# A change to a kernel

A Trainium2 kernel in raw Bass. Each change is traced through the code before it is run; then its result is given, and at the end why.

## The inputs

From the reference program:

~~~python
D_MODEL = 2048
BATCH = 1
SEQ = 512
DEPTH = 2
N_MIXERS = 4
MIX_WIDTH = D_MODEL
GROUP_WIDTH = MIX_WIDTH // N_MIXERS
HEAD_DIM = 128
N_HEADS = GROUP_WIDTH // HEAD_DIM
GLA_DK = HEAD_DIM // 2
GLA_DV = HEAD_DIM
GLA_RANK = 16
GLA_GATE_NORM = 16.0
GLA_CHUNK = 64
SWA_KV_HEADS = N_HEADS // 2
SWA_WINDOW = 128
DIFF_DQK = HEAD_DIM // 2
DIFF_BLOCK = 128
GDN_CONV = 4
GDN_CHUNK = 64
NORM_EPS = 1e-6
PROJ_SIZES = (
    N_HEADS * GLA_DK, N_HEADS * GLA_DK, N_HEADS * GLA_DV, GLA_RANK, GROUP_WIDTH,
    N_HEADS * HEAD_DIM, SWA_KV_HEADS * HEAD_DIM, SWA_KV_HEADS * HEAD_DIM, GROUP_WIDTH,
    N_HEADS * 2 * DIFF_DQK, N_HEADS * 2 * DIFF_DQK, N_HEADS * HEAD_DIM, GROUP_WIDTH,
    3 * GROUP_WIDTH, N_HEADS, N_HEADS, GROUP_WIDTH,
)
PROJ_WIDTH = 7192
kernel_name = "hybrid_parallel_heads_gla_swa_diff_gdn"
_drawn_inputs = setup_inputs
def setup_inputs(seed: int = 0) -> dict:
    key = jax.random.key(seed)
    ks = jax.random.split(key, 20)
    f32 = jnp.float32
    nrm = lambda k, shape: jax.random.normal(k, shape, f32)
    dt = jnp.exp(jax.random.uniform(ks[17], (DEPTH, N_HEADS), f32) * (math.log(0.1) - math.log(0.001)) + math.log(0.001))
    return {
        'x': nrm(ks[0], (BATCH, SEQ, D_MODEL)),
        'norm_g': 1.0 + 0.02 * nrm(ks[1], (DEPTH, D_MODEL)),
        'w_in': nrm(ks[2], (DEPTH, D_MODEL, PROJ_WIDTH)) * D_MODEL ** -0.5,
        'w_out': nrm(ks[3], (DEPTH, MIX_WIDTH, D_MODEL)) * MIX_WIDTH ** -0.5,
        'gla_w_lr2': nrm(ks[4], (DEPTH, GLA_RANK, N_HEADS * GLA_DK)) * GLA_RANK ** -0.5,
        'gla_b_lr2': 0.1 * nrm(ks[5], (DEPTH, N_HEADS * GLA_DK)),
        'gla_norm_g': 1.0 + 0.02 * nrm(ks[6], (DEPTH, GLA_DV)),
        'swa_q_norm_g': 1.0 + 0.02 * nrm(ks[7], (DEPTH, HEAD_DIM)),
        'swa_k_norm_g': 1.0 + 0.02 * nrm(ks[8], (DEPTH, HEAD_DIM)),
        'swa_sinks': nrm(ks[9], (DEPTH, N_HEADS)),
        'diff_q_norm_g': 1.0 + 0.02 * nrm(ks[10], (DEPTH, DIFF_DQK)),
        'diff_k_norm_g': 1.0 + 0.02 * nrm(ks[11], (DEPTH, DIFF_DQK)),
        'diff_lambda': 0.1 * nrm(ks[12], (DEPTH, 4, DIFF_DQK)),
        'diff_subln_g': 1.0 + 0.02 * nrm(ks[13], (DEPTH, HEAD_DIM)),
        'gdn_conv_w': nrm(ks[14], (DEPTH, GDN_CONV, 3 * GROUP_WIDTH)) * GDN_CONV ** -0.5,
        'gdn_A_log': jnp.log(jax.random.uniform(ks[15], (DEPTH, N_HEADS), f32, 1.0, 16.0)),
        'gdn_dt_bias': dt + jnp.log(-jnp.expm1(-dt)),
        'gdn_norm_g': 1.0 + 0.02 * nrm(ks[16], (DEPTH, HEAD_DIM)),
    }
def setup_inputs(seed=0):
    import zlib
    import numpy as np
    out = dict(_drawn_inputs(seed))
    spreads = {}
    factors = {'gla_b_lr2': 3.2,
     'gla_norm_g': 6.782,
     'swa_q_norm_g': 8.0,
     'swa_k_norm_g': 8.0,
     'diff_q_norm_g': 8.0,
     'diff_k_norm_g': 8.0,
     'diff_lambda': 4.35,
     'diff_subln_g': 8.0,
     'gdn_norm_g': 7.168,
     'swa_sinks': 64.0}
    for name, (base, spread) in spreads.items():
        noise = np.random.default_rng([zlib.crc32(name.encode()), seed]).standard_normal(out[name].shape)
        drawn = base * np.exp(spread * noise) if base else spread * noise
        out[name] = __import__('jax').numpy.asarray(drawn.astype(out[name].dtype))
    for name, factor in factors.items():
        out[name] = (out[name] * factor).astype(out[name].dtype)
    return out
~~~

## The kernel

This version passes the check below. Parts that the changes do not touch are left out, as marked.

~~~python
import math
from contextlib import ExitStack
import concourse.bass as bass
import numpy as np
from concourse import mybir
F32 = mybir.dt.float32
F32R = mybir.dt.float32r
U8 = mybir.dt.uint8
ALU = mybir.AluOpType
ACT = mybir.ActivationFunctionType
AX = mybir.AxisListType
P = 128
DEPTH, SEQ, D_MODEL = 2, 512, 2048
TILES = SEQ // P
KT = D_MODEL // P
GW = 512
HEADS, HD, DK = 4, 128, 64
# ... lines 18 to 47 left out
PC = dict(norm=0, y=16, gq_b=32, gk_b=33, gq_c=34, gk_c=35, conv=36)
# ... lines 49 to 55 left out
    def __init__(self, sem, steps, before=0):
        self.sem, self.steps, self.before = sem, steps, before
# ... lines 58 to 60 left out
    def at(self, layer, step):
        return layer * len(self.steps) + (self.before + self.place[step])
    def before_layer(self, layer):
        return layer * len(self.steps) + self.before
    def one(self, step):
        assert self.steps[self.given % len(self.steps)] == step, (self.steps[self.given % len(self.steps)], step)
        self.given += 1
        return 1
# ... lines 69 to 86 left out
def gdn_act():
    out = []
    for u in TWOS:
        a, b = 2 * u, 2 * u + 1
        out += [f"{t}.{x}" for t in (a, b) for x in "sqk ex lnk rk irk".split()]
        out += [f"{t}.cut{i}" for t in (a, b) for i in range(P // BLK)] + ([f"{t}.gate" for t in T] if u == 0 else [])
        if u:
            out += [f"{a-1}.lno", f"{a-1}.ro"]
        out += [f"u{u}.y", f"u{u}.y7", f"u{u}.tt0", f"{a}.sqq", f"u{u}.tt2", f"{b}.sqq", f"{a}.sqo", f"{a}.lno", f"{a}.ro", f"{b}.sqo"]
    return out + [f"{TILES-1}.lno", f"{TILES-1}.ro"]
def gdn_dve():
    y = "y0 y1 y2 y3".split()
    out = ["0.kn", "1.kn"] + [f"{t}.dx{h}" for t in (0, 1) for h in H]
    for u in TWOS:
        a, b = 2 * u, 2 * u + 1
        out += [f"{a}.{x}" for x in "red ke nb ei".split()]
# ... lines 103 to 105 left out
        out += [f"{t}.nt{h}" for t in (a, b) for h in H] + [f"{a}.qk", f"{b}.qk", f"u{u}.up", f"u{u}.first"]
        out += [f"u{u}.{x}{i}" for i in SUBST for x in ("row", "part", "sum")]
        out += [f"u{u}.in{i}" for i in range(P // BLK)] + [f"{a}.vn", f"{a}.r"]
        out += [f"{a-1}.{x}" for x in y] if u else [f"{t}.g3" for t in T]
        out += [f"u{u}.xt", f"{b}.vn", f"u{u}.x", f"{a}.qn"]
        out += [f"u{u}.tt1", f"{b}.r", f"{b}.qn"] + ([f"{a}.{x}" for x in "rn0 rn1 rn2 rn qs".split()] if u else []) + [f"{a}.w"]
        out += ([f"{a}.s{h}" for h in range(3)] if u else []) + [f"{a}.s", f"{a}.o"]
        out += [f"{a+2}.dx{h}" for h in H] if u + 1 < len(TWOS) else []
        out += [f"{t}.{x}" for t in (a, b) for x in ("redq", "cq")]
        out += [f"{b}.{x}" for x in "rn0 rn1 rn2 rn qs".split()] + [f"{a}.redo", f"{a}.mo"] + ([f"{a+2}.kn"] if u + 1 < len(TWOS) else []) + [f"{b}.w"]
        out += [f"{a}.{x}" for x in y] + ([f"{b}.s{x}" for x in ("0", "1", "2", "")] if b < TILES - 1 else [])
        out += [f"{b}.o"] + ([f"{b+2}.dx{h}" for h in H] + [f"{b+2}.kn"] if u + 1 < len(TWOS) else [])
# ... lines 118 to 139 stand in the diff
def swa_pe():
    out = []
    for t in T:
        out += ([f"{t-1}.pv"] if t else []) + [f"{t}.{x}" for x in "s0 s1 pt0 pt1".split()]
    return out + [f"{TILES-1}.pv"]
def swa_act():
    return [f"{t}.{x}" for t in T for x in ("gate p0 p1 p2 p3 es" if t else "gate p0 p1 p2 p3 es PT0").split()]
def swa_dve():
    out = []
    for t in T:
        out += [f"{t}.{x}" for x in ("b0 b1 b2 b3" if t == 0 else "b0 b1 b2 b3 cm").split()]
        out += [f"{t}.{x}" for x in "mx mxs nm es g3 den rd".split()]
        out += [f"{t}.{x}" for x in ("PT1 y0 y1 y2 y3" if t == 0 else "PTp PTo y0 y1 y2 y3").split()]
    return out
TURNED = "k0 k1".split()
NORM_ACT = "ck lnc rc".split()
NORM_DVE = "redc ck".split()
SWA_NORM_ACT = names("sq", T) + ["lnq", "rq", "sk", "lnk", "rk"] + names("gq", H) + names("sc", T) + ["lnc", "rc"]
SWA_NORM_DVE = "redq nq tq redk nk tk redc nc tc".split()
TWO_HEADS = 2
LONG_STAGES = {3: 20, 2: 19}
def dif_pe():
    out = []
    for t in reversed(T):
        out += [f"{t}.{x}" for x in ("s0 s1 t v" if t == 0 else "s0 s1 v" if t < TWO_HEADS else "s0 s1 s2 s3 v").split()]
    return out
def dif_act():
    out = []
    for t in reversed(T):
        old = [f"{t+1}.lno", f"{t+1}.ro"] if t < TILES - 1 else []
        if t < TWO_HEADS:
            out += [f"{t}.{x}" for x in "gate p00 p01 p10 p11".split()] + old
            out += [f"{t}.{x}" for x in ("p20 p21 p30 p31 sqo" if t else "p20 p21 p30 p31 wT sqo").split()]
        else:
            out += [f"{t}.{x}" for x in "gate p00 p01".split()] + old
            out += [f"{t}.{x}" for h in H[1:] for x in (f"p{h}0", f"p{h}1")] + [f"{t}.sqo"]
    return out + ["0.lno", "0.ro"]
def dif_dve():
    out = []
    for t in reversed(T):
        redo, y = ([f"{t+1}.redo"], [f"{t+1}.y{h}" for h in H]) if t < TILES - 1 else ([], [])
        if t < TWO_HEADS:
            out += [f"{t}.{x}" for x in "b00 b01 b10 b11 m0".split()] + redo
            out += [f"{t}.{x}" for x in "b20 b21 b30 b31 m1 r0 c0 w0 w1".split()] + y
            out += [f"{t}.{x}" for x in ("r1 c1 w2 w3 wt g3 os" if t else "r1 c1 w2 w3 g3 os").split()]
# ... lines 185 to 191 left out
def hybrid_trunk(nc, x, wstream, wsmall, pcol, prow, wlr, cf, masks, out, rows, hops):
    ctx = ExitStack()
    with ctx:
# ... lines 195 to 213 left out
        wlr_sb = sb("wlr_sb", [P, HEADS * DK])
        smT = sb("smT", [P, SEQ])
# ... lines 216 to 236 left out
        upto, after, upto_all, after_all = (cf_sb[:, 128 * i:128 * i + 128] for i in range(1, 5))
# ... lines 238 to 251 left out
        banks = ctx.enter_context(nc.psum_tensor("mix", [P, 4, GW], F32))
        mix = [banks[:, i] for i in range(4)]
        mh = [m.rearrange("p (h c) -> p h c", h=HEADS) for m in mix]
# ... lines 255 to 265 left out
        row_blk, part_blk = (mix[2 + i][:, 0:8 * BLK].rearrange("p (n c) -> p n c", n=8) for i in range(2))
# ... lines 267 to 270 left out
        end_fin = mix[0].rearrange("p (n c) -> p n c", n=8)
        end_pt = mix[1].rearrange("p (n c) -> p n c", n=8)
# ... lines 273 to 277 left out
        s12 = slot(12).rearrange("p a b -> p (a b)")
        s13 = slot(13).rearrange("p a b -> p (a b)")
        V = dict(T0=s12[:, 128:384], G=s12[:, 384:640], EB=s12[:, 640:896],
                 ENB=s13[:, 512:768], EBT=s12[:, 0:128].rearrange("p (j q c) -> p j q c", j=2, q=2),
                 QD=s13[:, 0:256], KI=s13[:, 256:512],
# ... lines 283 to 288 stand in the diff
                 SB=s7[:, 0:1024].rearrange("p (h c) -> p h c", h=HEADS),
                 PT=s7[:, 1024:2048].rearrange("p (h c) -> p h c", h=HEADS))
        turned_piece = dict(k0=smT[:, 0:256], k1=smT[:, 256:512])
        RQ = general[:, 0].rearrange("p (g c) -> p g c", c=DK)
        rsc_q = small[:, :, :].rearrange("p t c -> p (t c)")
# ... lines 294 to 312 left out
        wlr_in, masks_in = sem("wlr_in"), sem("masks_in")
# ... lines 314 to 351 left out
        S_ACT = Steps(sem("setup_act"), ["lnr", "rrow", "half", "eb", "aab", "ea", "la", "A", "L", "LT", "decs"] +
                      [f"yhi{k}" for k in range(3 * HEADS)] + ["yhiA", "yhiB"])
        S_DVE = Steps(sem("setup_dve"), ["smT", "xr", "turned", "ba", "b1", "beta", "nbeta", "av", "sp",
# ... lines 355 to 364 left out
        A_PE = Steps(sem("gla_pe"), gla_pe())
        A_ACT = Steps(sem("gla_act"), gla_act())
        A_DVE = Steps(sem("gla_dve"), ["zero_s", "zero_a", "upto"] + gla_dve())
# ... lines 368 to 371 left out
        Q_ACT = Steps(sem("scaled_act"), [f"q{t}" for t in T])
# ... lines 373 to 412 left out
        def _(pool):
# ... lines 414 to 432 left out
            for l in range(DEPTH):
                for i in range(PAIRS):
# ... lines 435 to 446 left out
                    for k in range(2):
# ... lines 448 to 455 left out
                        pool.tensor_tensor(w_lo[:, n % RING], w_raw[:, g % RAW, k], w_hi[:, g % HI, k].bitcast(F32),
                                           ALU.subtract).then_inc(w_ready, 1)
# ... lines 458 to 460 left out
        def _(pe):
# ... lines 462 to 519 left out
            def gdn(l):
# ... lines 521 to 529 left out
                def done(step, last):
                    last.then_inc(D_PE.sem, D_PE.one(step))
                def dve_at(step):
                    pe.wait_ge(D_DVE.sem, D_DVE.at(l, step))
                def act_at(step):
                    pe.wait_ge(D_ACT.sem, D_ACT.at(l, step))
# ... lines 536 to 539 left out
                for u in TWOS:
# ... lines 541 to 613 left out
                    products(b, 0, U["TT"][1], U["R"][1], "tr")
                    yield
                    dve_at(f"{b}.w")
                    if b < TILES - 1:
                        products(b, 1, U["KE"][1], U["W"], "s")
# ... lines 619 to 638 stand in the diff
                    pe.wait_ge(A_DVE.sem, A_DVE.at(l, f"{t}.s11" if t < TILES - 1 else f"{t}.s01"))
                    for h in H:
                        b, p = slice(DK * (h % 2), DK * (h % 2) + DK), h // 2
                        for j in range(2):
                            r = slice(CH * j, CH * j + CH)
                            last = nc.tensor.matmul(mh[3 - h % 2][r, h ^ 1], V["QKT"][t % 2][b, P * p + CH * j:P * p + CH * j + CH],
                                                    V["S"][b, (2 * t + j) % 3, p], start=False, stop=h > 1)
                    last.then_inc(A_PE.sem, A_PE.one(f"{t}.o"))
                pe.wait_ge(A_DVE.sem, A_DVE.at(l, f"{t}.qk33"))
# ... lines 648 to 650 left out
                for p in range(2):
                    for j in range(2):
                        for i in range(2):
                            r, c = slice(CH * j, CH * j + CH), slice(P * p + CH * j, P * p + CH * j + CH)
                            b, h = slice(DK * i, DK * i + DK), 2 * p + i
                            last = nc.tensor.matmul(mh[3 - i][r, h, r], V["QKT"][t % 2][b, 256 + c.start:256 + c.stop],
                                                    V["QKT"][t % 2][b, c], start=True, stop=True)
                last.then_inc(A_PE.sem, A_PE.one(f"{t}.a"))
                for h in H:
                    for j in range(2 if t < TILES - 1 else 1):
                        r = slice(CH * j, CH * j + CH)
                        o = slice(DK * (h % 2), DK * (h % 2) + DK)
# ... lines 663 to 668 stand in the diff
                if t:
                    pe.wait_ge(A_DVE.sem, A_DVE.at(l, f"{t-1}.y3"))
# ... lines 671 to 677 stand in the diff
                kv = slot(SLOT["bkv"])
                def values(t):
                    n = min(t, 1) + 1
                    if t:
                        pe.wait_ge(B_DVE.sem, B_DVE.at(l, f"{t}.PTo"))
# ... lines 683 to 693 left out
                else:
                    yield
                    pe.wait_ge(A_DVE.sem, A_DVE.at(l, f"{TILES-1}.y3"))
# ... lines 697 to 703 left out
                for h in H:
                    last = nc.tensor.matmul(mix[2 + h // 2][:, 256 * (h % 2):256 * (h % 2) + P * n], W["QT"][:, h, P * t:P * t + P],
# ... lines 706 to 712 left out
                for i in range(2):
                    pe.wait_ge(B_ACT.sem, B_ACT.at(l, f"{t}.p{2*i+1}"))
                    for h in (2 * i, 2 * i + 1):
                        last = nc.tensor.transpose(mix[i][:, 256 * (h % 2):256 * (h % 2) + P], W["SB"][:, h, 0:P], ident)
# ... lines 717 to 761 left out
                        last = nc.tensor.transpose(mh[2][:, h], Z["S"][h // 2][0][:, 256 * (h % 2):256 * (h % 2) + P],
                                                   ident)
# ... lines 764 to 804 left out
            def x_sums(l):
                if l == 0:
                    pe.wait_ge(consts_in, 16)
                pe.wait_ge(X_DVE.sem, X_DVE.at(l, "g3"))
# ... lines 809 to 815 left out
            for l in range(DEPTH):
# ... lines 817 to 831 left out
                def decay_ready(k, l=l):
                    if k == 8:
                        pe.wait_ge(S_DVE.sem, S_DVE.at(l, "gA"))
                        gl = glog[:, :, :].rearrange("p t h -> p (t h)")
# ... lines 836 to 869 left out
        def _(act):
# ... lines 871 to 879 left out
            def rms(l, St, t, ln, r, src, dst, scale, ready):
                ready()
                nc.scalar.activation(dst, src, ACT.Ln, bias=eps_t[:, :], scale=scale).then_inc(St.sem, St.one(ln))
                act.wait_ge(St.sem, St.at(l, ln))
                nc.scalar.activation(dst, dst, ACT.Exp, scale=-0.5).then_inc(St.sem, St.one(r))
# ... lines 885 to 902 left out
            def x_scale(l):
                s = lambda step: (S_ACT.sem, S_ACT.one(step))
# ... lines 905 to 908 left out
                nc.scalar.activation(rrow, rrow, ACT.Exp, scale=-0.5).then_inc(*s("rrow"))
# ... lines 910 to 937 left out
            for l in range(DEPTH):
                act.dma_start(wlr_sb[:, :], wlr[l:l + 1].rearrange("a r n -> (a r) n")).then_inc(wlr_in, 16)
                x_scale(l)
                def conv_gate(c):
# ... lines 942 to 944 left out
                    for b in range(4):
                        act.wait_ge(acc_free, acc_free_after(l, q, b))
                        nc.scalar.activation(slot(CONV[c])[:, b], slot(SLOT[c])[:, b], ACT.Copy,
                                             scale=pcv(l, PC["conv"] + 4 * (4 * q + b) + 3)) \
# ... lines 949 to 956 left out
                if l == 0:
                    act.wait_ge(lam_steps, 2 * DEPTH)
                    nc.scalar.activation(lam_exp, lam_sums, ACT.Exp).then_inc(lam_act, 1)
# ... lines 960 to 962 left out
                nc.scalar.activation(beta[:, :, :], small[:, :, 0:HEADS], ACT.Exp, scale=-1.0) \
                    .then_inc(S_ACT.sem, S_ACT.one("eb"))
# ... lines 965 to 969 left out
                nc.scalar.activation(t16, t16, ACT.Exp, scale=-1.0).then_inc(S_ACT.sem, S_ACT.one("ea"))
                act.wait_ge(S_ACT.sem, S_ACT.at(l, "ea"))
                nc.scalar.activation(t16, t16, ACT.Ln, bias=1.0).then_inc(S_ACT.sem, S_ACT.one("la"))
# ... lines 973 to 990 left out
                def out_scale(t):
                    mo = gs[t % 2]["mo"]
                    act.wait_ge(D_DVE.sem, D_DVE.at(l, f"{t}.mo"))
                    nc.scalar.activation(mo, mo, ACT.Ln).then_inc(D_ACT.sem, D_ACT.one(f"{t}.lno"))
                    act.wait_ge(D_ACT.sem, D_ACT.at(l, f"{t}.lno"))
                    nc.scalar.activation(mo, mo, ACT.Exp, scale=-0.5).then_inc(D_ACT.sem, D_ACT.one(f"{t}.ro"))
                def gdn():
                    w = lambda st, step: act.wait_ge(st.sem, st.at(l, step))
                    s = lambda step: (D_ACT.sem, D_ACT.one(step))
                    def natural(t):
                        G = gs[t % 2]
# ... lines 1002 to 1004 left out
                        nc.scalar.activation(U["EX"][t % 2], U["EX"][t % 2], ACT.Exp).then_inc(*s(f"{t}.ex"))
# ... lines 1006 to 1009 left out
                        nc.scalar.activation(G["rk"], G["lnk"], ACT.Exp, scale=-1.0).then_inc(*s(f"{t}.rk"))
                        nc.scalar.activation(G["irk"], G["lnk"], ACT.Exp, scale=0.5).then_inc(*s(f"{t}.irk"))
# ... lines 1012 to 1014 left out
                    for u in TWOS:
# ... lines 1016 to 1032 left out
                        for i in range(GAP):
                            yield
                            if u == 0 and i < TILES:
                                if i == 0:
                                    act.wait_ge(acc_free, acc_free_after(l, CHUNKS.index("dz"), 3))
                                nc.scalar.activation(slot(SLOT["bz"])[:, i], slot(SLOT["dz"])[:, i], ACT.Tanh) \
                                    .then_inc(*s(f"{i}.gate"))
# ... lines 1040 to 1063 left out
                for c, n in GDN_STAGES.items():
                    for _ in range(n - 1):
                        next(delta)
                    if c == "bz":
                        act.wait_ge(D_DVE.sem, D_DVE.at(l, f"{TILES-1}.g3"))
                    if c == "aq":
                        act.wait_ge(D_DVE.sem, D_DVE.at(l, f"{TILES-1}.qk"))
# ... lines 1071 to 1076 left out
                        take_out(l, c, (2, 3))
                out_scale(TILES - 1)
                def swa_inverse(c, r, width=HD):
                    act.wait_ge(G_DVE.sem, G_DVE.at(l, f"red{c}"))
                    nc.scalar.activation(r, r, ACT.Ln, bias=eps_t[:, :], scale=1.0 / width) \
# ... lines 1082 to 1100 stand in the diff
                    for m in ([t - 1] if t else []) + ([t] if t == TILES - 1 else []):
                        if m < t:
                            act.wait_ge(A_DVE.sem, A_DVE.at(l, f"{t}.at1"))
                        else:
                            act.wait_ge(A_PE.sem, A_PE.at(l, f"{m}.o"))
                        for i in range(2):
                            nc.scalar.activation(V["SQO"][:, i::2], mh[3 - i][:, 1 - i::2], ACT.Square) \
                                .then_inc(A_ACT.sem, A_ACT.one(f"{m}.sqo{i}"))
                        act.wait_ge(A_DVE.sem, A_DVE.at(l, f"{m}.redo"))
                        nc.scalar.activation(sa, ss[:, 0:4], ACT.Ln, bias=eps_t[:, :], scale=1.0 / HD) \
# ... lines 1111 to 1116 stand in the diff
                        swa_inverse("k", rsb_k)
                        act.wait_ge(G_DVE.sem, G_DVE.at(l, "tq"))
                        for h in H:
                            nc.scalar.activation(W["QT"][:, h], W["QT"][:, h], ACT.Copy, scale=pcv(l, PC["gq_b"])) \
                                .then_inc(G_ACT.sem, G_ACT.one(f"gq{h}"))
# ... lines 1122 to 1136 left out
                    if CHUNKS[8 + t] == "bkv":
                        act.wait_ge(acc_free, acc_free_after(l, CHUNKS.index("bkv"), 3))
                        act.wait_ge(A_DVE.sem, A_DVE.at(l, f"{t}.ki"))
# ... lines 1140 to 1142 left out
                def y_hi(k):
# ... lines 1144 to 1151 left out
                    nc.scalar.activation(actT_hi[:, k], src, ACT.Copy, scale=pcv(l, PC["y"] + k)) \
                        .then_inc(S_ACT.sem, S_ACT.one(f"yhi{k}"))
                def squares(t):
                    s = lambda step: (N_ACT.sem, N_ACT.one(f"{t}.{step}"))
# ... lines 1156 to 1176 left out
                def scaled_q(t):
                    act.wait_ge(hop_q, 64 * (TILES * l + t + 1))
                    nc.scalar.activation(slot(SLOT["cq"])[:, t].rearrange("p (h b c) -> p h b c", h=HEADS, c=BLK),
                                         ws[:, :].rearrange("p (b h c) -> p h b c", h=HEADS, c=BLK), ACT.Copy,
                                         scale=pcv(l, PC["gq_c"])).then_inc(Q_ACT.sem, Q_ACT.one(f"q{t}"))
                act.wait_ge(acc_free, acc_free_after(l, CHUNKS.index("ck"), 3))
                act.wait_ge(A_DVE.sem, A_DVE.at(l, f"{TILES-1}.y3"))
                squares(0)
                inverses(0)
                for t in T:
                    w = lambda st, s, t=t: act.wait_ge(st.sem, st.at(l, f"{t}.{s}"))
                    s = lambda step, t=t: (B_ACT.sem, B_ACT.one(f"{t}.{step}"))
                    if t:
                        act.wait_ge(B_DVE.sem, B_DVE.at(l, f"{t-1}.g3"))
                    nc.scalar.activation(W["GATE"], slot(SLOT["bz"])[:, t].rearrange("p (h c) -> p h c", h=HEADS),
                                         ACT.Tanh).then_inc(*s("gate"))
# ... lines 1193 to 1208 left out
                    nc.scalar.activation(sd, sd, ACT.Exp).then_inc(*s("es"))
# ... lines 1210 to 1236 left out
                def dif_scale(t):
                    act.wait_ge(C_DVE.sem, C_DVE.at(l, f"{t}.redo"))
                    nc.scalar.activation(stat[:, 44:48], ss[:, 0:4], ACT.Ln, bias=eps_t[:, :], scale=1.0 / HD) \
                        .then_inc(C_ACT.sem, C_ACT.one(f"{t}.lno"))
                    act.wait_ge(C_ACT.sem, C_ACT.at(l, f"{t}.lno"))
                    nc.scalar.activation(stat[:, 44:48], stat[:, 44:48], ACT.Exp, scale=-0.5) \
                        .then_inc(C_ACT.sem, C_ACT.one(f"{t}.ro"))
                for t in back:
                    w = lambda st, s, t=t: act.wait_ge(st.sem, st.at(l, f"{t}.{s}"))
                    s = lambda step, t=t: (C_ACT.sem, C_ACT.one(f"{t}.{step}"))
# ... lines 1247 to 1255 left out
                    nc.scalar.activation(Z["GATE"], slot(SLOT["cz"])[:, t].rearrange("p (h c) -> p h c", h=HEADS),
                                         ACT.Tanh).then_inc(*s("gate"))
# ... lines 1258 to 1269 left out
                    if t == 0:
# ... lines 1271 to 1273 left out
                        nc.scalar.activation(actT_hi[:, 3 * HEADS:KT, P:SEQ], Z["YT"], ACT.Copy,
                                             scale=pcv(l, PC["y"] + 3 * HEADS)) \
# ... lines 1276 to 1300 left out
        def _(dve):
# ... lines 1302 to 1304 left out
            dve.memset(smT[:, :], 1.0).then_inc(ones_done, 1)
# ... lines 1306 to 1314 left out
            def lambdas():
                dve.wait_ge(lam_act, 1)
                e = lam_exp.rearrange("p (l i) -> p l i", i=2)
                dve.tensor_tensor(neg_lam[:, :], e[:, :, 1], e[:, :, 0], ALU.subtract).then_inc(lam_steps, 1)
# ... lines 1319 to 1346 left out
            def x_total(l, n):
                a = 4 * (n % 2)
                s = lambda step: (X_DVE.sem, X_DVE.one(f"{step}{n}"))
# ... lines 1350 to 1356 left out
            def gate(St, l, t, Zs, tmp):
                dve.wait_ge({id(D_DVE): D_ACT, id(A_DVE): A_ACT, id(B_DVE): B_ACT, id(C_DVE): C_ACT}[id(St)].sem,
                            {id(D_DVE): D_ACT, id(A_DVE): A_ACT, id(B_DVE): B_ACT, id(C_DVE): C_ACT}[id(St)]
                            .at(l, f"{t}.gate"))
                dve.scalar_tensor_tensor(Zs, tmp, 1.0, Zs, ALU.add, ALU.mult).then_inc(St.sem, St.one(f"{t}.g3"))
# ... lines 1362 to 1379 left out
            for l in range(DEPTH):
                def sw(step):
                    dve.wait_ge(S_DVE.sem, S_DVE.at(l, step))
                def si(step):
                    return S_DVE.sem, S_DVE.one(step)
# ... lines 1385 to 1397 left out
                dve.tensor_tensor(smT[0:SMALL_ROWS, :], mix[0][0:SMALL_ROWS, :], rrow[0:SMALL_ROWS, :], ALU.mult).then_inc(*si("smT"))
# ... lines 1399 to 1424 left out
                def decayed(t):
                    for h in H:
                        dve.tensor_scalar(U["EX"][t % 2][:, h], unit(5, t)[:, h], glog[:, t, h:h + 1], 0.0,
                                          ALU.subtract, ALU.min).then_inc(D_DVE.sem, D_DVE.one(f"{t}.dx{h}"))
# ... lines 1429 to 1439 left out
                gw = lambda st, step: dve.wait_ge(st.sem, st.at(l, step))
                gi = lambda step: (D_DVE.sem, D_DVE.one(step))
                def turned_tile(c, t, dst, step):
# ... lines 1443 to 1447 left out
                    last.then_inc(*gi(f"{t}.{step}"))
# ... lines 1449 to 1453 left out
                dve.wait_ge(S_ACT.sem, S_ACT.at(l, "eb"))
# ... lines 1455 to 1491 left out
                def gdn_mean(t):
                    G = gs[t % 2]
                    gw(D_ACT, f"{t}.sqo")
                    dve.reduce_sum(G["redo"], U["W"], AX.X).then_inc(*gi(f"{t}.redo"))
# ... lines 1496 to 1505 left out
                def sums_of(t):
                    G, x = gs[t % 2], t % 2
                    gw(D_ACT, f"{t}.sqk")
                    dve.reduce_sum(G["ss"][:, 4:8], U["SQ"][:, 4:8], AX.X).then_inc(*gi(f"{t}.red"))
# ... lines 1510 to 1513 left out
                def q_sums(t):
                    G = gs[t % 2]
                    gw(D_ACT, f"{t}.sqq")
                    dve.reduce_sum(G["ss"][:, 0:4], U["QN"][t], AX.X).then_inc(*gi(f"{t}.redq"))
# ... lines 1518 to 1520 left out
                def gates_of(t):
                    G, x = gs[t % 2], t % 2
                    gw(D_ACT, f"{t}.irk")
                    dve.tensor_tensor(G["nb"], nbeta[:, t], G["rk"], ALU.mult).then_inc(*gi(f"{t}.nb"))
                    dve.tensor_tensor(U["EI"][x], U["EX"][x], heads(upto_all), ALU.mult).then_inc(*gi(f"{t}.ei"))
                def gram(t):
                    G, x = gs[t % 2], t % 2
# ... lines 1528 to 1532 left out
                def masked(t):
                    gw(D_PE, f"{t}.kq")
                    gw(D_DVE, f"{t}.ei")
                    dve.tensor_tensor(U["QK"][t % 2], mh[t % 2], U["EI"][t % 2], ALU.mult).then_inc(*gi(f"{t}.qk"))
# ... lines 1537 to 1541 left out
                def old_state(t):
# ... lines 1543 to 1545 left out
                    for h in H:
                        dve.scalar_tensor_tensor(R[:, h], mh[2][:, h], decs[:, 0, t, h:h + 1], R[:, h],
                                                 ALU.mult, ALU.subtract).then_inc(*gi(f"{t}.{('rn0', 'rn1', 'rn2', 'rn')[h]}"))
# ... lines 1549 to 1557 left out
                            dve.scalar_tensor_tensor(U["S"][:, h], U["S"][:, h], decs[:, 2, t, h:h + 1], mh[1][:, h],
                                                     ALU.mult, ALU.add).then_inc(*gi(f"{t}.{('s0', 's1', 's2', 's')[h]}"))
                    else:
                        dve.tensor_copy(U["S"], mh[1]).then_inc(*gi(f"{t}.s"))
                def outputs(t):
                    gw(D_PE, f"{t}.o")
                    if t:
                        gw(D_DVE, f"{t}.qs")
                        dve.tensor_tensor(U["QS"][t % 2], mh[0], U["QS"][t % 2], ALU.add).then_inc(*gi(f"{t}.o"))
                    else:
                        dve.tensor_copy(U["QS"][0], mh[0]).then_inc(*gi(f"{t}.o"))
                def block_inverse(u):
# ... lines 1570 to 1576 left out
                    for i in SUBST:
# ... lines 1578 to 1582 left out
                        dve.tensor_tensor(part_blk[:, :, 0:n], row_blk[:, :, 0:n],
                                          N_blk[:, :, i:i + 1].broadcast_to([P, 8, n]), ALU.mult) \
                            .then_inc(*gi(f"u{u}.part{i}"))
# ... lines 1586 to 1652 left out
                dve.memset(V["S"][:, 0], 0.0).then_inc(A_DVE.sem, A_DVE.one("zero_s"))
                dve.memset(V["AT"], 0.0).then_inc(A_DVE.sem, A_DVE.one("zero_a"))
                dve.tensor_copy(V["UPTO"], upto).then_inc(A_DVE.sem, A_DVE.one("upto"))
# ... lines 1656 to 1713 left out
                def output_sums(t):
                    dve.wait_ge(A_ACT.sem, A_ACT.at(l, f"{t}.sqo1"))
                    dve.reduce_sum(ss[:, 0:4], V["SQO"], AX.X).then_inc(A_DVE.sem, A_DVE.one(f"{t}.redo"))
                def outputs(t):
                    gz = slot(SLOT["az"])[:, t].rearrange("p (h c) -> p h c", h=HEADS)
                    dve.wait_ge(A_ACT.sem, A_ACT.at(l, f"{t}.ro"))
                    dve.wait_ge(A_DVE.sem, A_DVE.at(l, f"{t}.g3"))
# ... lines 1721 to 1737 stand in the diff
                    dve.scalar_tensor_tensor(V["QD"], V["EB"], DK ** -0.5, q, ALU.mult, ALU.mult).then_inc(*s("qd"))
                    dve.tensor_tensor(V["KI"], V["ENB"], k, ALU.mult).then_inc(*s("ki"))
                    w(A_DVE, "ki")
                    both = s13[:, 0:512].rearrange("p (n c) -> p n c", n=4)
                    turned = V["QKT"][t % 2].rearrange("p (n c) -> p n c", n=4)
                    for r in QUADS:
                        for c in QUADS:
                            rows, cs = slice(BLK * r, BLK * r + BLK), slice(BLK * c, BLK * c + BLK)
                            dve.transpose(turned[cs, :, rows], both[rows, :, cs]).then_inc(*s(f"qk{r}{c}"))
                    grown = V["EB"].rearrange("p (q c) -> p q c", q=2)
                    for j in range(2):
                        for c in QUADS:
                            rows, cs = slice(CH * j + BLK, CH * j + CH), slice(BLK * c, BLK * c + BLK)
                            dve.transpose(V["EBT"][cs, j], grown[rows, :, cs]).then_inc(*s(f"d{j}{c}"))
                    w(A_PE, "a")
                    for i in range(2):
                        plain()
                        dve.copy_predicated(V["AT"][:, i::2], heads(m_upto)[:, 0:2], mh[3 - i][:, i::2]) \
                            .then_inc(*s(f"at{i}"))
                    w(A_PE, "us")
                    w(A_DVE, "at1")
# ... lines 1759 to 1764 stand in the diff
                            w(A_DVE, "s01")
                        dve.tensor_tensor(new, mh[j][:, 0:2], old, ALU.add).then_inc(*s(f"u{j}"))
                        w(A_DVE, f"u{j}")
                        for p in range(2):
                            dve.tensor_scalar(new[:, p], new[:, p], V["EBT"][:, j, p, BLK - 1:BLK], None,
                                              ALU.mult).then_inc(*s(f"s{j}{p}"))
                    gz = slot(SLOT["az"])[:, t].rearrange("p (h c) -> p h c", h=HEADS)
                    gate(A_DVE, l, t, gz, V["GATE"])
                    if t == TILES - 1:
                        output_sums(t)
                        outputs(t)
                    if t == 0:
                        turn_blocks("dz", range(P // BLK))
                        dve.wait_ge(G_ACT.sem, G_ACT.at(l, f"sq{TILES-1}"))
# ... lines 1779 to 1789 left out
                def y_lo(k):
# ... lines 1791 to 1793 left out
                    dve.scalar_tensor_tensor(actT_lo[:, k], src, pcv(l, PC["y"] + k),
                                             actT_hi[:, k].bitcast(F32), ALU.mult, ALU.subtract) \
                        .then_inc(*si(f"ylo{k}"))
                def sums(t):
                    s = lambda step: (N_DVE.sem, N_DVE.one(f"{t}.{step}"))
                    dve.wait_ge(N_ACT.sem, N_ACT.at(l, f"{t}.ck"))
                    dve.reduce_sum(ss[:, 0:8], RQ, AX.X).then_inc(*s("redc"))
                def normalise(t):
                    s = lambda step: (N_DVE.sem, N_DVE.one(f"{t}.{step}"))
# ... lines 1803 to 1818 left out
                for t in T:
                    w = lambda st, s, t=t: dve.wait_ge(st.sem, st.at(l, f"{t}.{s}"))
                    s = lambda step, t=t: (B_DVE.sem, B_DVE.one(f"{t}.{step}"))
# ... lines 1822 to 1858 left out
                    else:
                        dve.tensor_copy(W["PT"][:, 2:4, 0:P],
                                        mix[1][:, :].rearrange("p (h c) -> p h c", h=2)[:, :, 0:P]).then_inc(*s("PT1"))
# ... lines 1862 to 1882 left out
                def y_lo_c(part, src, toks):
                    dve.wait_ge(S_ACT.sem, S_ACT.at(l, f"yhi{part}"))
                    hi, lo = (a[:, 3 * HEADS:KT, toks] for a in (actT_hi, actT_lo))
                    dve.scalar_tensor_tensor(lo, src, pcv(l, PC["y"] + 3 * HEADS), hi.bitcast(F32), ALU.mult,
                                             ALU.subtract).then_inc(*si(f"ylo{part}"))
# ... lines 1888 to 1896 left out
                dve.memset(smT[:, :], 1.0).then_inc(ones_done, 1)
# ... lines 1898 to 1900 left out
                def dif_out(t):
                    gz = slot(SLOT["cz"])[:, t].rearrange("p (h c) -> p h c", h=HEADS)
                    dve.wait_ge(C_ACT.sem, C_ACT.at(l, f"{t}.ro"))
# ... lines 1904 to 1907 left out
                for t in back:
                    w = lambda st, s, t=t: dve.wait_ge(st.sem, st.at(l, f"{t}.{s}"))
                    s = lambda step, t=t: (C_DVE.sem, C_DVE.one(f"{t}.{step}"))
# ... lines 1911 to 1916 left out
                                dve.scalar_tensor_tensor(Z["S"][g][m][:, 256 * i:256 * i + n],
                                                         dist[:, 384 - P * t:384 - P * t + n], -SLOPES_C[h],
                                                         mix[2 * g + m][:, 256 * i:256 * i + n], ALU.mult, ALU.add) \
# ... lines 1920 to 1934 left out
                            dve.scalar_tensor_tensor(Z["S"][g][0][:, c], Z["S"][g][1][:, c], stat[:, 24 + h:25 + h],
                                                     Z["S"][g][0][:, c], ALU.mult, ALU.add).then_inc(*s(f"w{h}"))
# ... lines 1937 to 2092 left out
~~~

## The check

Each version is built for the chip and then run in the instruction-level simulator with its race detector on. The run must end, and the outputs must be finite and agree with the reference within bounds. A version can fail by a data race, a semaphore race, a deadlock, NaN or inf, wrong values, a read of memory that it has not written, or a refusal by the build. The simulator fills memory that was never written with NaN and refuses most reads of bytes that still belong to an earlier tile.

## Change 1, to the kernel above

~~~diff
--- before.py
+++ after.py
@@ -118,22 +118,25 @@
     return out + [f"{TILES-1}.{x}" for x in ["redo", "mo"] + y]
 QUADS = range(P // BLK)
 def gla_pe():
-    out = []
+    out = ["0.u", "0.cum"]
     for t in T:
-        out += [f"{t}.u", f"{t}.cum"] + ([f"{t-1}.o"] if t else []) + [f"{t}.a", f"{t}.us"]
+        out += ([f"{t-1}.o"] if t else []) + [f"{t}.a", f"{t}.us"]
+        out += [f"{t+1}.u", f"{t+1}.cum"] if t < TILES - 1 else []
     return out + [f"{TILES-1}.o"]
 def gla_act():
-    out = []
+    out = ["0.abs", "0.e", "0.l"]
     for t in T:
-        out += [f"{t}.{x}" for x in "abs e l eb enb gate".split()]
-        out += [f"{m}.{x}" for m in ([t - 1] if t else []) + ([t] if t == TILES - 1 else []) for x in "sqo0 sqo1 lno ro".split()]
-    return out
+        out += [f"{t}.{x}" for x in "eb enb gate".split()]
+        out += [f"{t-1}.{x}" for x in "sqo0 sqo1 lno ro".split()] if t else []
+        out += [f"{t+1}.{x}" for x in "abs e l".split()] if t < TILES - 1 else []
+    return out + [f"{TILES-1}.{x}" for x in "sqo0 sqo1 lno ro".split()]
 def gla_dve():
-    out = []
+    out = ["0.g", "0.gh", "0.gl"]
     for t in T:
-        out += [f"{t}.{x}" for x in "g gh gl qd ki".split() + [f"qk{r}{c}" for r in QUADS for c in QUADS]]
+        out += [f"{t}.{x}" for x in ["qd", "ki"] + [f"qk{r}{c}" for r in QUADS for c in QUADS]]
         out += [f"{t}.d{j}{c}" for j in range(2) for c in QUADS] + [f"{t}.at0", f"{t}.at1"]
         out += ([f"{t-1}.redo"] + [f"{t-1}.y{h}" for h in H] if t else [])
+        out += [f"{t+1}.{x}" for x in "g gh gl".split()] if t < TILES - 1 else []
         out += [f"{t}.{x}" for x in ("u0 s00 s01 u1 s10 s11" if t < TILES - 1 else "u0 s00 s01").split()]
         out += [f"{t}.g3"]
     return out + [f"{TILES-1}.{x}" for x in "redo y0 y1 y2 y3".split()]
@@ -283,6 +286,7 @@
                  GH=halves[:, 0:256], GL=halves[:, 256:512], UPTO=halves[:, 512:640],
                  QKT=(s12[:, 1536:2048], s12[:, 1024:1536]), GATE=unit(13, 3), SQO=gen[1], AT=gen[0],
                  S=s13[:, 768:1536].rearrange("p (s p2 c) -> p s p2 c", s=3, p2=2))
+        low_rank, summed = mix[1][:, 256:512], mix[0][:, 256:512]
         s6 = slot(6).rearrange("p a b -> p (a b)")
         s7 = slot(7).rearrange("p a b -> p (a b)")
         W = dict(QT=slot(QT_SLOT), KT=s6[:, 0:1024].rearrange("p (g n) -> p g n", g=2), GATE=unit(6, 3),
@@ -619,20 +623,23 @@
                     products(b, 0, U["QK"][1], U["W"], "o")
                     yield
             def gla(l, t):
+                def gate_products(t):
+                    pe.wait_ge(wlr_in, l * 16 + 16)
+                    nc.tensor.matmul(low_rank, smT[:, t * P:t * P + P], wlr_sb[:, :],
+                                     start=True, stop=True).then_inc(A_PE.sem, A_PE.one(f"{t}.u"))
+                def sums_in_chunks(t):
+                    pe.wait_ge(A_DVE.sem, A_DVE.at(l, f"{t}.gl"))
+                    for part in ("GH", "GL"):
+                        last = nc.tensor.matmul(summed, V["UPTO"], V[part],
+                                                start=(part == "GH"), stop=(part == "GL"))
+                    last.then_inc(A_PE.sem, A_PE.one(f"{t}.cum"))
                 yield
-                if t:
-                    pe.wait_ge(A_DVE.sem, A_DVE.at(l, f"{t-1}.u1"))
-                else:
+                if t == 0:
                     pe.wait_ge(D_DVE.sem, D_DVE.at(l, f"{TILES-1}.y3"))
-                pe.wait_ge(wlr_in, l * 16 + 16)
-                nc.tensor.matmul(mix[1][:, 0:256], smT[:, t * P:t * P + P], wlr_sb[:, :],
-                                 start=True, stop=True).then_inc(A_PE.sem, A_PE.one(f"{t}.u"))
+                    gate_products(0)
                 yield
-                pe.wait_ge(A_DVE.sem, A_DVE.at(l, f"{t}.gl"))
-                for part in ("GH", "GL"):
-                    last = nc.tensor.matmul(mix[0][:, 0:256], V["UPTO"], V[part],
-                                            start=(part == "GH"), stop=(part == "GL"))
-                last.then_inc(A_PE.sem, A_PE.one(f"{t}.cum"))
+                if t == 0:
+                    sums_in_chunks(0)
                 yield
                 yield
                 def from_state(t):
@@ -663,6 +670,8 @@
                         last = nc.tensor.matmul(mh[j][o, h // 2], V["KI"][r, DK * h:DK * h + DK],
                                                 slot(SLOT["av"])[r, t, HD * h:HD * h + HD], start=True, stop=True)
                 last.then_inc(A_PE.sem, A_PE.one(f"{t}.us"))
+                if t < TILES - 1:
+                    gate_products(t + 1)
                 yield
                 yield
                 pe.wait_ge(A_DVE.sem, A_DVE.at(l, f"{t}.at1"))
@@ -671,7 +680,9 @@
                 for h in H:
                     nc.tensor.matmul(mh[3 - h % 2][:, h ^ 1], V["AT"][:, h],
                                      slot(SLOT["av"])[:, t, HD * h:HD * h + HD], start=h < 2, stop=False)
-                if t == TILES - 1:
+                if t < TILES - 1:
+                    sums_in_chunks(t + 1)
+                else:
                     from_state(t)
                 yield
             def swa(l, t):
@@ -1082,19 +1093,23 @@
                         .then_inc(G_ACT.sem, G_ACT.one(f"ln{c}"))
                     act.wait_ge(G_ACT.sem, G_ACT.at(l, f"ln{c}"))
                     nc.scalar.activation(r, r, ACT.Exp, scale=-0.5).then_inc(G_ACT.sem, G_ACT.one(f"r{c}"))
+                def soft_plus(t):
+                    act.wait_ge(A_PE.sem, A_PE.at(l, f"{t}.u"))
+                    nc.scalar.activation(V["T0"], low_rank, ACT.Abs).then_inc(A_ACT.sem, A_ACT.one(f"{t}.abs"))
+                    act.wait_ge(A_ACT.sem, A_ACT.at(l, f"{t}.abs"))
+                    nc.scalar.activation(V["T0"], V["T0"], ACT.Exp, scale=-1.0).then_inc(A_ACT.sem, A_ACT.one(f"{t}.e"))
+                    act.wait_ge(A_ACT.sem, A_ACT.at(l, f"{t}.e"))
+                    nc.scalar.activation(V["T0"], V["T0"], ACT.Ln, bias=1.0).then_inc(A_ACT.sem, A_ACT.one(f"{t}.l"))
+                soft_plus(0)
                 for t in T:
                     w = lambda st, s, t=t: act.wait_ge(st.sem, st.at(l, f"{t}.{s}"))
                     s = lambda step, t=t: (A_ACT.sem, A_ACT.one(f"{t}.{step}"))
-                    w(A_PE, "u")
-                    nc.scalar.activation(V["T0"], mix[1][:, 0:256], ACT.Abs).then_inc(*s("abs"))
-                    w(A_ACT, "abs")
-                    nc.scalar.activation(V["T0"], V["T0"], ACT.Exp, scale=-1.0).then_inc(*s("e"))
-                    w(A_ACT, "e")
-                    nc.scalar.activation(V["T0"], V["T0"], ACT.Ln, bias=1.0).then_inc(*s("l"))
                     w(A_PE, "cum")
-                    nc.scalar.activation(V["EB"], mix[0][:, 0:256], ACT.Exp, scale=1.0 / 16).then_inc(*s("eb"))
-                    nc.scalar.activation(V["ENB"], mix[0][:, 0:256], ACT.Exp, scale=-1.0 / 16).then_inc(*s("enb"))
+                    nc.scalar.activation(V["EB"], summed, ACT.Exp, scale=1.0 / 16).then_inc(*s("eb"))
+                    nc.scalar.activation(V["ENB"], summed, ACT.Exp, scale=-1.0 / 16).then_inc(*s("enb"))
                     gz = slot(SLOT["az"])[:, t].rearrange("p (h c) -> p h c", h=HEADS)
+                    if t:
+                        act.wait_ge(A_DVE.sem, A_DVE.at(l, f"{t-1}.g3"))
                     nc.scalar.activation(V["GATE"], gz, ACT.Tanh).then_inc(*s("gate"))
                     if t == TILES - 1:
                         swa_inverse("c", rsc_q, DK)
@@ -1111,6 +1126,8 @@
                             .then_inc(A_ACT.sem, A_ACT.one(f"{m}.lno"))
                         act.wait_ge(A_ACT.sem, A_ACT.at(l, f"{m}.lno"))
                         nc.scalar.activation(sa, sa, ACT.Exp, scale=-0.5).then_inc(A_ACT.sem, A_ACT.one(f"{m}.ro"))
+                    if t < TILES - 1:
+                        soft_plus(t + 1)
                     if CHUNKS[8 + t] == "bkv":
                         swa_inverse("q", rsb_q)
                     if CHUNKS[8 + t] == "cq":
@@ -1721,17 +1738,19 @@
                     for h in H:
                         dve.scalar_tensor_tensor(gz[:, h], mh[3 - h % 2][:, h ^ 1], sa[:, h:h + 1], gz[:, h],
                                                  ALU.mult, ALU.mult).then_inc(A_DVE.sem, A_DVE.one(f"{t}.y{h}"))
+                def log_gates(t):
+                    s = lambda step: (A_DVE.sem, A_DVE.one(f"{t}.{step}"))
+                    dve.wait_ge(A_ACT.sem, A_ACT.at(l, f"{t}.l"))
+                    dve.scalar_tensor_tensor(V["G"], low_rank, 0.0, V["T0"], ALU.min, ALU.subtract).then_inc(*s("g"))
+                    dve.wait_ge(A_DVE.sem, A_DVE.at(l, f"{t}.g"))
+                    dve.tensor_copy(V["GH"], V["G"]).then_inc(*s("gh"))
+                    dve.wait_ge(A_DVE.sem, A_DVE.at(l, f"{t}.gh"))
+                    dve.tensor_tensor(V["GL"], V["G"], V["GH"].bitcast(F32), ALU.subtract).then_inc(*s("gl"))
+                log_gates(0)
                 for t in T:
                     w = lambda st, s, t=t: dve.wait_ge(st.sem, st.at(l, f"{t}.{s}"))
                     s = lambda step, t=t: (A_DVE.sem, A_DVE.one(f"{t}.{step}"))
                     q, k = slot(SLOT["aq"])[:, t, 0:256], slot(SLOT["aq"])[:, t, 256:512]
-                    w(A_ACT, "l")
-                    dve.scalar_tensor_tensor(V["G"], mix[1][:, 0:256], 0.0, V["T0"], ALU.min, ALU.subtract) \
-                        .then_inc(*s("g"))
-                    w(A_DVE, "g")
-                    dve.tensor_copy(V["GH"], V["G"]).then_inc(*s("gh"))
-                    w(A_DVE, "gh")
-                    dve.tensor_tensor(V["GL"], V["G"], V["GH"].bitcast(F32), ALU.subtract).then_inc(*s("gl"))
                     w(A_ACT, "enb")
                     if t == 0:
                         dve.wait_ge(acc_free, acc_free_after(l, CHUNKS.index("av"), 3))
@@ -1759,6 +1778,8 @@
                     if t:
                         output_sums(t - 1)
                         outputs(t - 1)
+                    if t < TILES - 1:
+                        log_gates(t + 1)
                     for j in range(2 if t < TILES - 1 else 1):
                         old, new = V["S"][:, (2 * t + j) % 3], V["S"][:, (2 * t + j + 1) % 3]
                         if j:
~~~

### Trace

1. The hunks, in order.
- Step lists: `gla_pe`, `gla_act`, `gla_dve` move `u`, `cum`, `abs e l`, `g gh gl` of tile t+1 into trip t.
- New names: `low_rank = mix[1][:, 256:512]`, `summed = mix[0][:, 256:512]`; formerly columns 0:256 of the same banks.
- PE `gla`: `gate_products`, `sums_in_chunks`; the wait on `{t-1}.u1` is removed; tile 0's products come first.
- PE: `gate_products(t + 1)` right after `{t}.us`.
- PE: `sums_in_chunks(t + 1)` after the `V["AT"]` matmuls.
- ACT: `soft_plus` reads `low_rank`, writes `V["T0"]`; `eb`, `enb` read `summed`; new wait on `{t-1}.g3`.
- ACT: `soft_plus(t + 1)` after the m loop.
- DVE: `log_gates` reads `low_rank`, `T0`, writes `G`, `GH`, `GL`.
- DVE: `log_gates(t + 1)` before the state update.

2. Do the lists match the issue order (`one` asserts)? PE: 0.u, 0.cum, 0.a, 0.us, 1.u, 1.cum, 0.o, 1.a, and finally 3.a, 3.us, 3.o. The list gives the same, with `from_state(t-1)` called before `a` (that call is left out, lines 648 to 650). ACT, t=3: eb enb gate, m=2, m=3, no `soft_plus`; the list ends with 2.sqo0..ro then 3.sqo0..ro. ACT, t=1: eb enb gate, 0.sqo0..ro, 2.abs e l, as listed. DVE, t=1: at1, 0.redo, 0.y0..3, 2.g gh gl, u0 .. s11, g3, as listed. Counts per layer are unchanged, so `at(l, ...)` stays consistent.

3. Operands. `low_rank` is 256 fp32 columns inside one 2 KiB bank. `scalar_tensor_tensor(V["G"], low_rank, 0.0, V["T0"], ...)` has one PSUM input. No allocation grows. First writers: `0.u` writes `low_rank` before ACT's wait on it, and `0.cum` writes `summed` before `w(A_PE, "cum")`.

4. Byte layout of banks 0 and 1. `us` writes `mh[j][o, h // 2]`: h//2 is 0 or 1, so columns 0:256 of bank j (j=0,1). DVE reads `mh[j][:, 0:2]` in `u{j}`, the same columns 0:256. The new names take columns 256:512 of these banks: disjoint bytes, shared banks. The Trainium skill, "PSUM — Partial Sum Buffer", states that two engines touching one bank and quadrant at once collide even at disjoint columns, reads against reads included, and that the guard must go by bank. All these accesses span 128 partitions, so every pair of engines on bank 0 or 1 needs an order.

5. Bank 1, PE write `{t+1}.u` against DVE. t=0: PE issues 0.us, then 1.u with only `wait_ge(wlr_in, ...)`. DVE's bank 1 read `0.u1` follows `log_gates(1)`, which waits for ACT `1.l`, after `1.abs`, after PE `1.u` completes. So 1.u precedes 0.u1. The earlier readers for t=1: 2.u against DVE `0.u1` and `1.g`. PE waited for `1.qk33` before 1.a; DVE issued 0.u1 and 1.g earlier on its in-order queue, and `from_state(0)` waited on `0.s11`, which followed `w(A_DVE, "u1")`. ACT `1.abs` precedes `1.l`, which `1.g` waited for. Closed by those waits.

6. Bank 1, ACT `{t+1}.abs` against DVE `{t}.u1`, and `us` (j=1) against `abs`. `abs` waits for `{t+1}.u`, issued after the `us` matmuls; the Trainium skill, "TensorE: Matmul & The Clock Gate", says matmuls start and end in program order. DVE's u1 comes after the wait on `{t+1}.l`. Both ordered. The `start=True` of `{t+1}.u` clears the written-bits of bank 1, not data, and the `us` groups are single matmuls already finished, so the values DVE reads survive.

7. Bank 0, PE write `{t+1}.cum` against DVE read `{t}.u0`. t=0 on DVE: `log_gates(1)` ends with `tensor_tensor(V["GL"], ...).then_inc(*s("gl"))`. The next instruction is j=0: `dve.tensor_tensor(new, mh[j][:, 0:2], old, ALU.add)`, reading bank 0, columns 0:256. The `w(A_DVE, "s01")` sits under `if j:`, so j=0 has no wait at all. On PE, `sums_in_chunks(1)` waits only `A_DVE.at(l, "1.gl")` and then writes `summed`, bank 0, columns 256:512, partitions 0 to 127. Does anything earlier on PE wait for `0.u0`? The printed waits before it are `{t}.at1` and `{t-1}.y3`, both earlier in the DVE list than `{t+1}.gl`. Does DVE wait for `1.cum` before `0.u0`? Its PE waits in trip 0 are `a` and `us`; `1.cum` reaches DVE only through `w(A_ACT, "enb")` in trip 1. In the passing version the removed `pe.wait_ge(A_DVE.sem, A_DVE.at(l, f"{t-1}.u1"))` ordered both `u` and `cum` behind these reads. Now the same increment, `1.gl`, releases the two matmuls into bank 0 while DVE proceeds straight to its read of bank 0. The pair is unordered in both directions: a bank conflict. It recurs at t=1 (2.cum with 1.u0) and t=2 (3.cum with 2.u0); t=3 issues no `cum`. Between the yields at lines 675 to 677 no printed wait intervenes; what the driver interleaves at the yields (lines 817 to 869) is left out, but the last yield lies before the wait on `at1`.

8. Bank 0, ACT against DVE. ACT `1.eb` waits only for PE `1.cum` and reads `summed`; it too is unordered against DVE `0.u0` on bank 0. This is a second conflict that follows the first. The reverse, `{t}.us` writing bank 0 after `{t}.eb`/`enb`: PE waited `qk33`, after DVE's `w(A_ACT, "enb")`. Ordered.

9. SBUF reuse. `T0`: `2.abs` overwrites what DVE `1.g` read; PE `2.u` follows the wait on `1.qk33`, and `1.gh` waited on `1.g`. `GH`/`GL`: `2.gh` overwrites what `1.cum` read; DVE waited on `1.enb`, which followed ACT's wait on `1.cum`. `GATE`: covered by the new wait on `{t-1}.g3`. `EB`: `1.eb` overwrites what the `0.d..` transposes read; it follows `1.cum`, after `1.gl`, later on DVE's queue with self-waits on `at1` and `gh` between. `smT` as `turned_piece` is written by code left out; its reads by `gate_products` only move earlier.

10. Deadlock? t=1: DVE `0.redo` needs ACT `0.sqo1`, which needs DVE `1.at1`, issued earlier. ACT `2.abs` needs PE `2.u`, after `1.us`, which needs only `1.qk33`. DVE `2.g` needs `2.l`; PE `2.cum` needs `2.gl` and `0.y3`, both reachable. ACT `1.gate` needs `0.g3`, which needs `0.gate` and `1.l`, both issued before. The `swa_inverse("q")` wait follows `soft_plus`, so DVE is not starved. No printed cycle.

11. Weighing. The build, the counts, the values and progress hold on the printed lines. The one finding is bank 0: matmul `1.cum` writing columns 256:512 while DVE `0.u0` reads columns 0:256, with no semaphore between them on any schedule, first met in layer 0, tile 0; ACT's `1.eb` adds a second pair. The bytes are disjoint, so the outcome rests on the conflict being judged by bank, as the PSUM page defines it. Forecast: a data race by PSUM bank conflict.

Verdict before the run: it fails with a data race (chance of passing: 17 in 100).

### Result

The version failed with a data race.

~~~text
PsumBankConflict: PSUM bank conflict (core 0): PE WRITE(mix) and the earlier DVE READ(mix) both use PSUM bank 4, partitions 0-31, and nothing orders them: the earlier instruction is DVE instruction #683 and engine PE is only synchronized with DVE instructions through #682.
Prior Instruction I-14456 : DVE TensorTensor out=[dt.float32@slots_set+21504:[[22528, 128], [1, 256]]] in=[dt.float32@mix_set:[[2048, 128], [1, 256]], dt.float32@slots_set+21248:[[22528, 128], [1, 256]]] op=AluOpType.add  update:S[gla_dve]++1
Current Instruction I-5165 :  PE Matmult wait:S[gla_dve]>=37 out=[dt.float32@mix_set+256:[[2048, 128], [1, 256]]] in=[dt.float32r@halves_set:[[768, 128], [1, 256]], dt.float32r@halves_set+512:[[768, 128], [1, 128]]] start_tensor_calc=True stop_tensor_calc=False tile_size=(128, 128) tile_position=(0, 0) 
~~~

## Trying a fix

Step 7 found this: the prior DVE TensorTensor #683 is `0.u0`, and the PE Matmult's `S[gla_dve]>=37` is `1.gl`, #682, one increment short. A repair can put `cum` behind `u0`; a wait before `cum` also orders step 8's `eb`.

~~~diff
--- before.py
+++ after.py
@@ -629,5 +629,5 @@
                                      start=True, stop=True).then_inc(A_PE.sem, A_PE.one(f"{t}.u"))
                 def sums_in_chunks(t):
-                    pe.wait_ge(A_DVE.sem, A_DVE.at(l, f"{t}.gl"))
+                    pe.wait_ge(A_DVE.sem, A_DVE.at(l, f"{t-1}.u0" if t else "0.gl"))
                     for part in ("GH", "GL"):
                         last = nc.tensor.matmul(summed, V["UPTO"], V[part],
~~~

In the DVE list `{t-1}.u0` directly follows `{t}.gl`, so the new count covers both; for tile 1 it is 38. `u0` needs `us`, the previous tile's outputs and `log_gates`, none of which needs the `cum` being held, so no cycle shows. No increment or space changes, and bank 1 was already ordered by `{t}.l`. What remains is a fault in the left-out interleaving that the first one hid. Chance of passing: 88 in 100.

The patched version passed the check.

The pass confirms that the count of `{t-1}.u0` orders `cum` behind the bank 0 read, and that the later `eb` follows it; it was not run on a chip. The patch cures the fault and adds only that order: it gives up the overlap of `cum` with `u0`, while `u`, `abs e l` and `g gh gl` stay early. A DVE wait on `{t+1}.cum` before `u0` would not by itself order step 8's pair. For bank 1, `{t}.l` puts only `{t}.u` and `{t}.abs` before `{t-1}.u1`; PE's later writes there are held by the wait on `qk33`, as in step 5.

## Why change 1 failed

The rule comes from the Trainium skill's "PSUM — Partial Sum Buffer": two engines on one bank and quadrant need an order, even at disjoint columns. In the original kernel the removed wait on `{t-1}.u1` held `u` and `cum` behind these reads.

A chip is exposed too: the page reports status 1004 and mostly wrong reads when such accesses overlap.

The trace in hindsight. Step 7 decided it; the message names that pair. Slips, none affecting the verdict:
- Step 4, "All these accesses span 128 partitions": each `us` matmul writes `o`, 64 partitions.
- Step 7, "only through `w(A_ACT, "enb")`": `w(A_PE, "a")` in trip 1 also follows `1.cum`, though later in DVE's queue.
- Step 7, "The printed waits before it are": the list leaves out, among others, the wait on `{t}.qk33`, which is also earlier in the DVE list than `{t+1}.gl`.
- Step 10, "needs only `1.qk33`": on step 2's order, `1.us` also stands behind the wait on `0.s11`.

Steps 2, 5, 7 and 9 leaned on left-out lines: the `from_state` call, the driver, `smT`. The message settles that conflicts go by bank and that no unseen wait ordered this pair. Step 8's `1.eb` against `0.u0` is unreported and unsettled for the failing version: "waits only for PE `1.cum`" passes over the waits ACT may meet between `soft_plus(1)` and `1.eb`, such as the `G_DVE` wait in `swa_inverse`, whose trip depends on the left-out `CHUNKS`.

To carry over. When a matmul is moved earlier into spare columns of a PSUM bank that another engine still reads or writes, check that each such access to the same bank and quadrant is ordered before the matmul, by its own wait or an earlier one, or waits for the matmul. Disjoint columns do not replace a removed wait.
